# A change to a kernel

A Trainium2 kernel in raw Bass. Each change is traced through the code before it is run; then its result is given, and at the end why.

## The inputs

From the reference program:

~~~python
D_MODEL = 1024
BATCH = 1
SEQ = 1024
DEPTH = 1
DEC_BATCH = 8
DEC_SEQ = 1
PAST_LEN = 512
PAGE_SIZE = 128
N_HEADS = 8
HEAD_DIM = 64
D_ATTN = N_HEADS * HEAD_DIM
D_CONV = D_MODEL - D_ATTN
N_IDX_HEADS = 8
IDX_DIM = 64
TOPK_MAX = 256
CONV_WIDTH = 31
FFN_CONV_WIDTH = 3
D_FF = 2816
N_MEM = 256
MEM_HEADS = 4
MEM_HEAD_DIM = 64
D_MEM_ATTN = MEM_HEADS * MEM_HEAD_DIM
REL_BUCKETS = 32
REL_MAX_DIST = 128
Q_BLOCK = 128
D_IN = 3 * D_ATTN + N_IDX_HEADS * IDX_DIM + IDX_DIM + N_IDX_HEADS + 2 * D_CONV
RMS_EPS = 1e-6
LN_EPS = 1e-5
NEG_INF = -1e30
kernel_name = "hymba_dsa_conformer_convffn_decode_step"
~~~

The reference program's inputs, by name, type and shape:

~~~text
x_prompt: float32 [1, 1024, 1024]
x_sample: float32 [8, 1, 1024]
mem_prompt: float32 [1, 256, 1024]
cache_k: float32 [1, 40, 128, 8, 64]
cache_v: float32 [1, 40, 128, 8, 64]
cache_idx_k: float32 [1, 40, 128, 64]
page_table: int32 [8, 4]
cache_conv: float32 [1, 8, 30, 512]
cache_ffn: float32 [1, 8, 2, 5632]
cache_mem_k: float32 [1, 8, 256, 4, 64]
cache_mem_v: float32 [1, 8, 256, 4, 64]
rel_bias: float32 [32, 8]
norm_mix: float32 [1, 1024]
w_in: float32 [1, 1024, 3144]
conv_dw: float32 [1, 31, 512]
conv_db: float32 [1, 512]
conv_ln_g: float32 [1, 512]
conv_ln_b: float32 [1, 512]
w_o: float32 [1, 1024, 1024]
norm_mem_q: float32 [1, 1024]
norm_mem_kv: float32 [1, 1024]
w_cq: float32 [1, 1024, 256]
w_ckv: float32 [1, 1024, 512]
w_co: float32 [1, 256, 1024]
norm_ffn: float32 [1, 1024]
w_up: float32 [1, 1024, 5632]
ffn_dw: float32 [1, 3, 5632]
ffn_db: float32 [1, 5632]
w_down: float32 [1, 2816, 1024]
norm_final: float32 [1024]
~~~

## The kernel

This version passes the check below. Parts that the changes do not touch are left out, as marked.

~~~python
from contextlib import ExitStack
import numpy as np
import concourse.bass as bass
from concourse import mybir
F32 = mybir.dt.float32
F32R = mybir.dt.float32r
I32 = mybir.dt.int32
ALU = mybir.AluOpType
ACT = mybir.ActivationFunctionType
AX = mybir.AxisListType
P = 128
D = 1024
KT = D // P
S = 1024
NB = S // P
DB = 8
T = S + DB
CH = T // 3
NH = 8
DH = 64
DA = NH * DH
CT = DA // P
PAST = 512
NPG = PAST // P
TOPK = 256
TOPK_S = (PAST + 1) // 4
CW = 31
HALO = CW - 1
NM = 256
MH = 4
DFF = 2816
FT = DFF // P
NG = FT // 2
REPLACED = -3.4e38
CAUSAL = -3.0e38
NEG = -1e30
TAKEN = -3.35e38
NIN = 25
RMS_EPS, LN_EPS = 1e-6, 1e-5
R8 = 8 ** -0.5
def bucket(n):
    n = max(n, 0)
    if n < 16:
        return n
    return min(16 + int(np.float32(np.log(np.float32(n) / 16) / np.log(8.0) * 16)), 31)
def constants():
    toep = np.zeros((32, 384), np.float32)
# ... lines 48 to 54 left out
    same = (np.arange(64)[:, None] // 8 == np.arange(8)[None, :]).astype(np.float32)
    return {
        "c_ident": np.eye(P, dtype=np.float32), "c_toep": toep, "c_samp": samp, "c_causal": causal,
        "c_same": same, "c_sameT": np.ascontiguousarray(same.T),
    }
class Chain:
    def __init__(self, eng, sem):
        self.eng, self.sem, self.n = eng, sem, 0
    def link(self, ins):
        ins.then_inc(self.sem, 1)
        self.n = self.n + 1
        self.eng.wait_ge(self.sem, self.n)
def order_of_w_in():
    steps = [("slot", j) for j in range(5)] + [("ki", 0)]
    idx = [("idx", b) for b in range(2, NB)]
    for m in range(4):
        steps += [("slot", 5 + m), ("ktok", m)] + idx[:2]
        idx = idx[2:]
    for m in range(4):
        steps += [("slot", 9 + m), ("vtok", m)]
    steps += [("slot", 13 + m) for m in range(4)]
    steps += [("slot", 17 + m) for m in range(8)] + [("ctok", 0)]
    return steps
def aux_before(what, i=0):
    n = 0
    for kind, j in order_of_w_in():
        if (kind, j) == (what, i):
            return n
        n += {"slot": 0, "ki": 3, "ktok": 3, "vtok": 3, "ctok": 4}.get(kind, 8 * (1 + (j > 3)))
    return n
IN_SLOTS = ([("qi", m, 1536 + m * P, P) for m in range(4)] + [("kw", 0, 2048, 72)]
            + [("k", m, 512 + m * P, P) for m in range(4)] + [("v", m, 1024 + m * P, P) for m in range(4)]
            + [("q", m, m * P, P) for m in range(4)]
            + [x for m in range(4) for x in (("ga", m, 2120 + m * P, P), ("gb", m, 2632 + m * P, P))])
SLOT_CKV, SLOT_IN = 0, 4
SLOT_O = SLOT_IN + NIN
SLOT_CQ = SLOT_O + 8
SLOT_CO = SLOT_CQ + 2
SLOT_F = SLOT_CO + 2
SLOTS = SLOT_F + 6 * NG
def ffn_slot(r):
    if r < 4:
        return "up", 0, r
    if r >= 6 * NG - 2:
        return "down", NG - 1, r - (6 * NG - 2)
    g, q = divmod(r - 4, 6)
    return ("up", g + 1, q) if q < 4 else ("down", g, q - 4)
def up_tile(g, q):
    return 2 * g + q // 2 + (q % 2) * FT
def units_of(j):
    if j < SLOT_IN:
        return 1
    if j < SLOT_CO:
        return 3
    if j < SLOT_F:
        return 12
    r = j - SLOT_F
    if r < 4:
        return 3
    return 12 if r >= 6 * NG - 2 or (r - 4) % 6 >= 4 else 3
UNITS_TO = [sum(units_of(i) for i in range(j)) for j in range(SLOTS + 1)]
FFN0 = UNITS_TO[SLOT_F]
DOWN_END = [UNITS_TO[SLOT_F + r + 1] for r in range(6 * NG) if ffn_slot(r)[0] == "down" and ffn_slot(r)[2] == 1]
RES_AT = {1: 6, 2: 6 + 24, 3: 6 + 48 + 24 * NG - 24}
IDX_EXT = {b: P * (b + 1) for b in range(2, NB)}
IDX_AT = {b: sum(IDX_EXT[i] for i in range(2, b)) for b in range(2, NB)}
IDX_UNITS = [(b, h, f, min(512, IDX_EXT[b] - 512 * f)) for b in range(2, NB) for h in range(NH)
             for f in range(-(-IDX_EXT[b] // 512))]
IDX_AUX = [aux_before("idx", b) + sum(1 for x in IDX_UNITS[:n] if x[0] == b) + 1 for n, (b, _, _, _) in enumerate(IDX_UNITS)]
AUX_IN = aux_before("end")
ITEMS = [(b, h) for b in range(NB) for h in range(NH)]
N_ITEMS, N_LATE, N_PAGES = len(ITEMS), sum(1 for b, _ in ITEMS if b >= 4), DB * NPG
def build(nc, a, o):
    ctx = ExitStack()
    base = (nc.sbuf_base + 63) // 64 * 64
    class Region:
        def __init__(self, start, size):
            self.start, self.end, self.at = start, start + size, start
        def take(self, name, shape, dt=F32):
            n = int(np.prod(shape[1:])) * 4
            t = nc.alloc_sbuf_tensor_at(name, shape, dt, offset=self.at)
            self.at += (n + 31) // 32 * 32
            assert self.at <= self.end, (name, self.at - self.start, self.end - self.start)
            return t
        def again(self, skip=0):
            return Region(self.start + skip, self.end - self.start - skip)
    XB = KT * T * 4
    rc = Region(base, 14496)
    rw = Region(rc.end, 6 * 4096)
    rh = Region(rw.end, 2 * XB)
    rx = Region(rh.end, XB)
    rz = Region(rx.end, nc.sbuf_usable_end - rx.end)
    rxz = Region(rx.start, rz.end - rx.start)
    def sem(name):
        return ctx.enter_context(nc.semaphore(name))
    ident = rc.take("ident", [P, P])
    ones = rc.take("ones", [P, P])
    causal = rc.take("causal", [P, P])
    same = rc.take("same", [64, 8])
    sameT = rc.take("sameT", [8, 64])
    ptab = rc.take("ptab", [1, DB * NPG], I32)
    vec = rc.take("vec", [P, 52])
    cw = rc.take("cw", [P, CW * CT])
# ... lines 158 to 160 left out
    s8 = rc.take("s8", [P, 8])
# ... lines 162 to 170 left out
    ps = ctx.enter_context(nc.psum_tensor("ps", [P, 8, 512], F32))
# ... lines 172 to 196 left out
    rbt = rn.take("rbt", [32, NH])
    toep = rn.take("toep", [32, 384])
# ... lines 199 to 203 left out
    sc = r.take("sc", [P, sum(IDX_EXT.values())])
    u = r.take("u", [P, CT, HALO + S])
    kw = r.take("kw", [72, T])
    ki2 = r.take("ki2", [P, T])
    us = r.take("us", [P, CT, DB, CW])
    ksm = r.take("ksm", [DB, 2, DA])
    mid = r.at - rxz.start
    ga = r.take("ga", [P, T])
    gb = [r.take(f"gb{i}", [P, CH]) for i in range(2)]
    rr = [r.take(f"rr{i}", [P, 512]) for i in range(2)]
    kit = r.again(r.at - r.start).take("kit", [P, NB, DH])
    vT1 = r.take("vT1", [P, T])
    ks = [r.take(f"ks{i}", [P, NB, P]) for i in range(2)]
    r = rxz.again(mid)
    cpt = r.take("cpt", [HALO, DA])
    cst = r.take("cst", [DB, DA])
    r = rxz.again(mid + 4 * T + 8 * CH)
    ccr = r.take("ccr", [4 * HALO, 2, DA])
    kism = rc.take("kism", [DB, DH])
    rl = rh.again(XB + 4 * T * 4)
    y = rl.take("conv_sum", [P, CT, T])
    r = rxz.again(mid)
    lq = [r.take(f"ln_sq{i}", [P, T]) for i in range(2)]
    lr = r.take("ln_rstd", [P, T])
    lh = [r.take(f"ln_h{i}", [P, T]) for i in range(2)]
# ... lines 229 to 241 left out
    KEYS = PAST + 1
# ... lines 243 to 295 left out
    x_spill = nc.dram_tensor("x_spill", [P, KT * T], F32).ap()
    toep_d = nc.dram_tensor("toep_d", [P, NH * 384], F32).ap()
# ... lines 298 to 302 left out
    w_hi, w_lo, g_done = sem("w_hi"), sem("w_lo"), sem("g_done")
# ... lines 304 to 309 left out
    m_sq, m_ss, m_var, m_rstd, m_h, m_hi, m_lo = (sem("m_" + x) for x in ("sq", "ss", "var", "rstd", "h", "hi", "lo"))
    ckv_c, mkv_t, mkv_c = sem("ckv_c"), sem("mkv_t"), sem("mkv_c")
    mem_out = sem("mem_out")
    NPAR = 19
    in_c, aux_t, aux_c, ki_dup, ki_out = sem("in_c"), sem("aux_t"), sem("aux_c"), sem("ki_dup"), sem("ki_out")
    idx_c, gb_ok, u_ok = sem("idx_c"), sem("gb_ok"), sem("u_ok")
    kv_out = [sem(f"kv_out{i}") for i in range(2)]
    ksm_out, cc_in, conv_out = sem("ksm_out"), sem("cc_in"), sem("conv_out")
    tap, y_ok, ln_s, ln_c, ln_sq, ln_ss = (sem(x) for x in ("tap", "y_ok", "ln_s", "ln_c", "ln_sq", "ln_ss"))
    ln_var, ln_rstd, ln_h, ln_act, ln_hi, ln_lo = (sem(x) for x in ("ln_var", "ln_rstd", "ln_h", "ln_act", "ln_hi", "ln_lo"))
# ... lines 320 to 323 left out
    A = a
# ... lines 325 to 338 left out
    def pair(n):
        return ps[:, 2 * (n % 2):2 * (n % 2) + 2, :].rearrange("p a n -> p (a n)")
    def late(n):
        return sum(1 for b, _ in ITEMS[:n] if b >= 4)
    def slot_source(j):
        raw = wr[j % 2]
        tile8 = raw[:, :].rearrange("p (k n) -> p k n", n=P)
        tile2 = raw[:, :].rearrange("p (k n) -> p k n", n=512)
        rows = lambda w: w[0].rearrange("(k p) n -> p k n", p=P)
        if j < SLOT_IN:
            return rows(A["w_ckv"])[:, :, j * P:(j + 1) * P], tile8
        if j < SLOT_O:
            _, _, c0, n = IN_SLOTS[j - SLOT_IN]
            return rows(A["w_in"])[:, :, c0:c0 + n], tile8[:, :, 0:n]
        if j < SLOT_CQ:
            m = j - SLOT_O
            return rows(A["w_o"])[:, :, m * P:(m + 1) * P], tile8
        if j < SLOT_CO:
            m = j - SLOT_CQ
            return rows(A["w_cq"])[:, :, m * P:(m + 1) * P], tile8
        if j >= SLOT_F:
            kind, g, q = ffn_slot(j - SLOT_F)
            if kind == "up":
                m = up_tile(g, q)
                return rows(A["w_up"])[:, :, m * P:(m + 1) * P], tile8
            down = A["w_down"][0, 2 * P * g:2 * P * (g + 1), :].rearrange("(k p) n -> p k n", p=P)
            return down[:, :, q * 512:(q + 1) * 512], tile2
        m = j - SLOT_CO
        return rows(A["w_co"])[:, :, m * 512:(m + 1) * 512], tile2
    def w8(w, j):
        return w[j % 2][:, :].rearrange("p (k n) -> p k n", n=P)
    @block.sync
    def _(sp):
        sp.dma_start(xs[:, 0:4, :], A["x_prompt"][0, 0:512, :].rearrange("(t p) d -> p t d", p=P)).then_inc(x_in, 16)
        for t, src in ((ident, "c_ident"), (causal, "c_causal"), (same, "c_same"), (sameT, "c_sameT"),
                       (rbt, "rel_bias"), (toep, "c_toep")):
            sp.dma_start(t[:, :], A[src]).then_inc(par_in, 16)
        for i, n in enumerate(("norm_mix", "norm_mem_q", "norm_mem_kv", "norm_ffn")):
            sp.dma_start(prm[8 * i:8 * i + 8, :], A[n][0].rearrange("(r c) -> r c", c=P)).then_inc(par_in, 16)
# ... lines 378 to 389 left out
        sp.dma_start(x_spill, xT[:, :, :].rearrange("p k t -> p (k t)")).then_inc(spilled, 16)
        def load(j):
            if j >= 2:
                sp.wait_ge(w_lo, j - 1)
            src, dst = slot_source(j)
            sp.dma_start(dst, src).then_inc(w_raw[j % 2], 16)
        for j in range(SLOT_O):
            load(j)
        sp.wait_ge(idx_c, len(IDX_UNITS))
        sp.dma_start(ccr[:, :, :], A["cache_conv"][0].rearrange("(g b) j c -> (b j) g c", g=2)).then_inc(cc_in, 16)
        sp.dma_start(o["conv_sample"][0, :, 0:HALO - 1, :], A["cache_conv"][0, :, 1:HALO, :]).then_inc(conv_out, 16)
        load(SLOT_O)
        load(SLOT_O + 1)
        sp.wait_ge(ln_lo, CT)
        toeplitz = bass.AP(toep_d.tensor, P - 1, [[NH * 384 - 1, P], [384, NH], [1, 2 * P]])
        sp.dma_start(bt[:, :, :], toeplitz).then_inc(bt_in, 16)
# ... lines 406 to 408 left out
        sp.wait_ge(aT_lo, NB)
        sp.dma_start(srb1[:, :], A["rel_bias"]).then_inc(srb_in, 16)
        sp.dma_start(samp[:, :], A["c_samp"]).then_inc(srb_in, 16)
        def page(i):
            return sp.value_load(ptab[0:1, i:i + 1], min_val=0, max_val=A["cache_k"].shape[1] - 1)
        for i in range(DB * NPG):
            sp.dma_start(kip[:, i, :], A["cache_idx_k"][0, bass.ds(page(i), 1)].rearrange("a p d -> p (a d)")).then_inc(kip_in, 16)
        for i in range(DB * NPG):
            if i >= 4:
                sp.wait_ge(sk_t, i - 3)
            sp.dma_start(kpg[i % 4][:, :], A["cache_k"][0, bass.ds(page(i), 1)].rearrange("a p h d -> p (a h d)")).then_inc(kp_in[i % 4], 16)
        for b in range(DB):
            if b >= 2:
                sp.wait_ge(sv_t, b - 1)
            for q in range(NPG):
                sp.dma_start(vpg[b % 2][:, q, :], A["cache_v"][0, bass.ds(page(NPG * b + q), 1)].rearrange("a p h d -> p (a h d)")).then_inc(vp_in[b % 2], 16)
        sp.wait_ge(s_lo, 1)
        sp.dma_start(xT[:, :, :].rearrange("p k t -> p (k t)"), x_spill).then_inc(x_back, 16)
# ... lines 427 to 456 left out
    def _(pool):
# ... lines 458 to 460 left out
        def split(j):
            pool.wait_ge(w_raw[j % 2], 16 * (j // 2 + 1))
            if j >= 2:
                pool.wait_ge(g_done, UNITS_TO[j - 1])
            n = IN_SLOTS[j - SLOT_IN][3] if SLOT_IN <= j < SLOT_O else P
            view = lambda w: w[j % 2][:, :].rearrange("p (k n) -> p k n", n=P)[:, :, 0:n]
            pool.tensor_scalar(view(wh), view(wr), 1.0, 0.0, ALU.mult, ALU.add).then_inc(w_hi, 1)
            pool.wait_ge(w_hi, j + 1)
            pool.tensor_tensor(view(wl), view(wr), view(wh).bitcast(F32), ALU.subtract).then_inc(w_lo, 1)
        for j in range(SLOT_IN):
            split(j)
        def gate(m):
            for c in range(3):
                n = 3 * m + c
                t0, t1 = c * CH, min((c + 1) * CH, S)
                pool.wait_ge(gb_ok, n + 1)
                mm = pool.tensor_tensor(u[:, m, HALO + t0:HALO + t1], ga[:, t0:t1], gb[n % 2][:, 0:t1 - t0], ALU.mult)
                if c == 2:
                    mm = pool.tensor_tensor(us[:, m, :, HALO], ga[:, S:T], gb[n % 2][:, S - t0:CH], ALU.mult)
                mm.then_inc(u_ok, 1)
        for js in range(NIN):
            split(SLOT_IN + js)
            if js == 17:
                pool.memset(u[:, :, 0:HALO], 0.0)
            if js >= 20 and js % 2 == 0:
                gate((js - 20) // 2)
        gate(3)
        split(SLOT_O)
        split(SLOT_O + 1)
        pool.wait_ge(bt_in, 16)
        pool.tensor_tensor(bt[:, :, P:2 * P], bt[:, :, P:2 * P], causal[:, :].unsqueeze(1).to_broadcast([P, NH, P]),
                           ALU.add).then_inc(bt_ok, 1)
        pool.wait_ge(bt_ok, 1)
        for b in range(2, NB):
# ... lines 495 to 497 left out
            pool.tensor_tensor(nb[:, :, :], bt[:, :, :], near.unsqueeze(1).to_broadcast([P, NH, 2 * P]),
                               ALU.add).then_inc(nb_ok, 1)
        pool.wait_ge(aT_lo, NB)
        pool.memset(qbd[:, :, :, :], 0.0).then_inc(qbd_z, 1)
# ... lines 502 to 522 left out
    def _(act):
# ... lines 524 to 544 left out
        def squares(i):
            for k in range(KT):
                n = KT * i + k
                if n == 0:
                    act.wait_ge(xt_c, 2 * NB + 1)
                    act.wait_ge(toep_out, 16)
                if n >= 2:
                    act.wait_ge(n_acc, n - 1)
                if i:
                    act.wait_ge(res_c, RES_AT[i] + 3 * (k + 1))
                act.activation(nsq[n % 2][:, :], xT[:, k, :], ACT.Square).then_inc(n_sq, 1)
        def norm(i):
            if i < 3:
                squares(i)
            act.wait_ge(n_var, i + 1)
            act.activation(nr[:, :], nr[:, :], ACT.Sqrt).then_inc(n_rstd, 1)
        def norm_hi(i):
            for k in range(KT):
                act.wait_ge(n_h, KT * i + k + 1)
                act.activation(hh[:, k, :], nh_[k % 2][:, :], ACT.Copy).then_inc(n_hi, 1)
# ... lines 565 to 617 left out
        def aux(n):
            act.wait_ge(aux_t, n + 1)
            return ps[:, 6 + n % 2, :]
        def tokens_out(kv, m):
            nonlocal n_aux, n_ktok
            r, buf = n_ktok % 2, ks[n_ktok % 2]
            if n_ktok >= 2:
                act.wait_ge(kv_out[r], 16 * (n_ktok // 2))
            for g in range(2):
                act.activation(buf[:, 4 * g:4 * g + 4, :], aux(n_aux).rearrange("p (t n) -> p t n", t=4),
                               ACT.Copy).then_inc(aux_c, 1)
                n_aux += 1
            act.activation(ksm[:, kv, m * P:(m + 1) * P], aux(n_aux)[0:DB, 0:P], ACT.Copy).then_inc(aux_c, 1)
            n_aux += 1
            act.wait_ge(aux_c, n_aux)
            dst = o["v_prompt" if kv else "k_prompt"][0, 0].rearrange("(t p) h d -> p t (h d)", p=P)
            act.dma_start(dst[:, :, m * P:(m + 1) * P], buf[:, :, :]).then_inc(kv_out[r], 16)
            n_ktok += 1
        for kind, i in order_of_w_in():
# ... lines 637 to 648 left out
            elif kind == "ki":
                for g in range(3):
                    src = aux(n_aux)
                    if g < 2:
                        v4 = src.rearrange("p (t n) -> p t n", t=4)
                        act.activation(kit[:, 4 * g:4 * g + 4, :], v4[:, :, 0:DH], ACT.Copy)
                        act.activation(wj[:, 4 * g:4 * g + 4, :], v4[:, :, DH:72], ACT.Copy, scale=R8).then_inc(aux_c, 1)
                    else:
                        act.activation(kism[:, :], src[0:DB, 0:DH], ACT.Copy).then_inc(aux_c, 1)
                    n_aux += 1
                act.wait_ge(aux_c, n_aux)
                act.dma_start(o["idx_k_prompt"][0, 0].rearrange("(t p) d -> p t d", p=P), kit[:, :, :]).then_inc(ki_out, 16)
                act.dma_start(o["idx_k_sample"][0, :, 0, :], kism[:, :]).then_inc(ki_out, 16)
            elif kind == "idx":
                for n, (b, h, f, w) in enumerate(IDX_UNITS):
                    if b == i:
                        if n >= 2:
                            act.wait_ge(idx_c, n - 1)
                        act.activation(rr[n % 2][:, 0:w], aux(n_aux)[:, 0:w], ACT.Relu, scale=DH ** -0.5).then_inc(aux_c, 1)
                        n_aux += 1
            elif kind == "ktok":
                tokens_out(0, i)
            elif kind == "vtok":
                tokens_out(1, i)
            else:
                act.dma_start(o["k_sample"][0, :, 0].rearrange("b h d -> b (h d)"), ksm[:, 0, :]).then_inc(ksm_out, 16)
                act.dma_start(o["v_sample"][0, :, 0].rearrange("b h d -> b (h d)"), ksm[:, 1, :]).then_inc(ksm_out, 16)
                act.activation(cpt[:, :], aux(n_aux)[0:HALO, :], ACT.Copy).then_inc(aux_c, 1)
                act.activation(cst[:, :], aux(n_aux + 1)[0:DB, :], ACT.Copy).then_inc(aux_c, 1)
                n_aux += 2
                act.wait_ge(aux_c, n_aux)
                act.dma_start(o["conv_prompt"][0, 0], cpt[:, :]).then_inc(conv_out, 16)
                act.dma_start(o["conv_sample"][0, :, HALO - 1, :], cst[:, :]).then_inc(conv_out, 16)
                for g in range(2):
                    src = aux(n_aux)
                    for m in range(CT):
                        mm = act.activation(us[:, m, 4 * g:4 * g + 4, 0:HALO],
                                            src[:, m * 120:(m + 1) * 120].rearrange("p (b j) -> p b j", b=4), ACT.Copy)
                    mm.then_inc(aux_c, 1)
                    n_aux += 1
        act.activation(kws[:, :], kw[:, S:T], ACT.Copy)
        act.wait_ge(ksm_out, 32)
        act.wait_ge(conv_out, 48)
        for r in range(2):
            act.wait_ge(kv_out[r], 64)
        for m in range(CT):
            act.wait_ge(ln_c, m + 1)
            if m >= 2:
                act.wait_ge(ln_ss, m - 1)
            act.activation(lq[m % 2][:, :], y[:, m, :], ACT.Square).then_inc(ln_sq, 1)
        act.wait_ge(ln_var, 1)
        act.activation(lr[:, :], lr[:, :], ACT.Sqrt).then_inc(ln_rstd, 1)
        for m in range(CT):
            act.wait_ge(ln_h, m + 1)
            act.activation(lh[m % 2][:, :], lh[m % 2][:, :], ACT.Silu, scale=vec[:, 44 + m:45 + m],
                           bias=vec[:, 48 + m:49 + m]).then_inc(ln_act, 1)
            act.wait_ge(ln_act, m + 1)
            act.activation(hh[:, CT + m, :], lh[m % 2][:, :], ACT.Copy).then_inc(ln_hi, 1)
        for i in range(len(ITEMS) + 8):
            if i < len(ITEMS):
# ... lines 709 to 713 left out
                act.activation(row, row, ACT.Exp, bias=mx[:, i % 4, 2:3], scale=DH ** -0.5,
                               accum_out=rs[:, b % 2, h:h + 1]).then_inc(exp_ok, 1)
            if 2 <= i < len(ITEMS) + 2:
                n = i - 2
# ... lines 718 to 844 left out
    def _(dve):
# ... lines 846 to 877 left out
        def norm_lo(n):
            k = n % KT
            dve.wait_ge(n_hi, n + 1)
            dve.tensor_tensor(hl[:, k, :], nh_[k % 2][:, :], hh[:, k, :].bitcast(F32), ALU.subtract).then_inc(n_lo, 1)
# ... lines 882 to 897 left out
        for n, (b, h, f, w) in enumerate(IDX_UNITS):
            dst = sc[:, IDX_AT[b] + 512 * f:IDX_AT[b] + 512 * f + w]
            dve.wait_ge(aux_c, IDX_AUX[n])
            if h == 0:
                dve.tensor_scalar(dst, rr[n % 2][:, 0:w], wj[:, b, 0:1], None, ALU.mult).then_inc(idx_c, 1)
            else:
                dve.wait_ge(idx_c, n + 1 - (-(-IDX_EXT[b] // 512)))
                dve.scalar_tensor_tensor(out=dst, in0=rr[n % 2][:, 0:w], scalar=wj[:, b, h:h + 1], in1=dst,
                                         op0=ALU.mult, op1=ALU.add).then_inc(idx_c, 1)
        dve.wait_ge(idx_c, len(IDX_UNITS))
        for b in range(2, NB):
            diag = sc[:, IDX_AT[b] + P * b:IDX_AT[b] + P * (b + 1)]
            mm = dve.scalar_tensor_tensor(out=diag, in0=causal[:, :], scalar=CAUSAL / NEG, in1=diag, op0=ALU.mult, op1=ALU.add)
        self_.link(mm)
        for b in range(2, NB):
            row = sc[:, IDX_AT[b]:IDX_AT[b] + IDX_EXT[b]]
            for _ in range(TOPK // 8):
                self_.link(dve.max(s8[:, :], row))
                self_.link(dve.match_replace(row, s8[:, :], row, REPLACED))
            self_.link(dve.tensor_scalar(row, row, TAKEN, NEG, ALU.is_gt, ALU.mult))
        dve.wait_ge(u_ok, 3 * CT)
        dve.wait_ge(g_done, UNITS_TO[SLOT_O])
        for m in range(CT):
            dve.tensor_scalar(y[:, m, 0:S], u[:, m, 0:S], cw[:, m:m + 1], vec[:, 40 + m:41 + m], ALU.mult, ALU.add).then_inc(tap, 1)
        with dve.Fori(1, CW) as j:
            for m in range(CT):
                dve.wait_ge(tap, CT * j + (m + 1 - CT))
                dve.scalar_tensor_tensor(out=y[:, m, 0:S], in0=u[:, m, bass.ds(j, S)],
                                         scalar=cw[:, bass.ds(CT * j + m, 1)], in1=y[:, m, 0:S],
                                         op0=ALU.mult, op1=ALU.add).then_inc(tap, 1)
        dve.wait_ge(aux_c, AUX_IN)
        taps = cw[:, :].rearrange("p (j m) -> p m j", m=CT)
        for m in range(CT):
            mm = dve.tensor_tensor(us[:, m, :, :], us[:, m, :, :], taps[:, m, :].unsqueeze(1).to_broadcast([P, DB, CW]), ALU.mult)
        self_.link(mm)
        for m in range(CT):
            mm = dve.tensor_reduce(usr[:, m, :], us[:, m, :, :], AX.X, ALU.add)
        self_.link(mm)
        for m in range(CT):
            mm = dve.tensor_scalar(y[:, m, S:T], usr[:, m, :], vec[:, 40 + m:41 + m], None, ALU.add)
        mm.then_inc(y_ok, 1)
        c3 = lambda x: x.rearrange("p (c n) -> p c n", c=3)
        dve.wait_ge(ln_s, 1)
        dve.wait_ge(y_ok, 1)
        dve.wait_ge(tap, CT * CW)
        for m in range(CT):
            dve.scalar_tensor_tensor(out=c3(y[:, m, :]), in0=ps[:, 0:3, 0:CH], scalar=-1.0 / DA, in1=c3(y[:, m, :]),
                                     op0=ALU.mult, op1=ALU.add).then_inc(ln_c, 1)
        dve.wait_ge(ln_ss, CT)
        self_.link(dve.tensor_scalar(c3(lr[:, :]), ps[:, 3:6, 0:CH], 1.0 / DA, LN_EPS, ALU.mult, ALU.add))
        dve.reciprocal(lr[:, :], lr[:, :]).then_inc(ln_var, 1)
        dve.wait_ge(ln_rstd, 1)
        def ln_low(m):
            dve.wait_ge(ln_hi, m + 1)
            dve.tensor_tensor(hl[:, CT + m, :], lh[m % 2][:, :], hh[:, CT + m, :].bitcast(F32), ALU.subtract).then_inc(ln_lo, 1)
        for m in range(CT):
            if m >= 2:
                dve.wait_ge(ln_lo, m - 1)
            dve.tensor_tensor(lh[m % 2][:, :], y[:, m, :], lr[:, :], ALU.mult).then_inc(ln_h, 1)
            if m >= 1:
                ln_low(m - 1)
        dve.wait_ge(ln_h, CT)
        ln_low(CT - 1)
        for i in range(len(ITEMS) + 9):
            if i < len(ITEMS):
# ... lines 963 to 971 left out
                if h == 0:
                    dve.wait_ge(nb_ok, b - 1) if b >= 2 else dve.wait_ge(bt_ok, 1)
                add = nb[:, h, :] if b >= 2 else bt[:, h, P * (1 - b):2 * P]
                ins = dve.tensor_tensor_reduce(out=lg[i % 2][:, k0:ext], in0=pair(i)[:, k0:ext], in1=add, scale=1.0, scalar=CAUSAL,
# ... lines 976 to 1015 left out
        for _ in range(TOPK_S // 8):
# ... lines 1017 to 1023 left out
        self_.link(dve.tensor_tensor_reduce(out=sself[:, :], in0=ps[0:64, 3, 0:8], in1=same[:, :], scale=1.0, scalar=0.0,
                                            op0=ALU.mult, op1=ALU.add, accum_out=ssm[:, 1:2]))
# ... lines 1026 to 1041 left out
        def add_to_x(m, unit, bank, count):
            for c in range(3):
                cols = slice(c * CH, (c + 1) * CH)
                dve.wait_ge(g_done, unit + c + 1)
                dve.tensor_tensor(xT[:, m, cols], xT[:, m, cols], ps[:, bank + c, 0:CH], ALU.add).then_inc(res_c, 1)
# ... lines 1047 to 1109 left out
        def down(g, half, unit0):
            for m in range(4 * half, 4 * half + 4):
                for c in range(3):
                    n = 3 * m + c
                    cols = slice(c * CH, (c + 1) * CH)
                    dve.wait_ge(g_done, unit0 + n + 1)
                    dve.wait_ge(res_c, 6 + 48 + 24 * g + n)
                    dve.tensor_tensor(xT[:, m, cols], xT[:, m, cols], ps[:, 6 + n % 2, 0:CH], ALU.add).then_inc(res_c, 1)
# ... lines 1118 to 1139 left out
    def _(pe):
        def tr(out, in_):
            n = in_.shape[0]
            q = in_.start_partition() if callable(in_.start_partition) else in_.start_partition
            return pe.transpose(out, in_, ident[q:q + n, q:q + n])
        def gemm(out, j, m0, m, ktiles, hi, lo, width=P):
            view = lambda w: w[j % 2][:, :].rearrange("p (k n) -> p k n", n=width)
            for k in range(ktiles):
                for q, (w, x) in enumerate(((wh, hi), (wh, lo), (wl, hi))):
                    mm = pe.matmul(out, view(w)[:, k, m0:m0 + m], x(k), start=(k == 0 and q == 0),
                                   stop=(k == ktiles - 1 and q == 2))
            return mm
# ... lines 1152 to 1204 left out
        def norm_sum(i):
            pe.wait_ge(n_acc, KT * (i + 1))
            for c in range(3):
                mm = pe.matmul(ps[:, c, 0:CH], ones[:, :], nr[:, c * CH:(c + 1) * CH], start=True, stop=True)
            mm.then_inc(n_ss, 1)
        norm_sum(0)
        n_aux = 0
        def aux():
            nonlocal n_aux
            if n_aux >= 2:
                pe.wait_ge(aux_c, n_aux - 1)
            n_aux += 1
            return ps[:, 6 + (n_aux - 1) % 2, :]
        def in_slot(js):
            kind, m, _, cols = IN_SLOTS[js]
            j = SLOT_IN + js
            pe.wait_ge(w_lo, j + 1)
            for c in range(3):
                if js >= 2:
                    pe.wait_ge(in_c, 3 * js + c - 5)
                out = ps[0:cols, 3 * (js % 2) + c, 0:CH]
                at = slice(c * CH, (c + 1) * CH)
                gemm(out, j, 0, cols, KT, lambda k: hh[:, k, at], lambda k: hl[:, k, at]).then_inc(g_done, 1)
        def tokens(src):
            for g in range(2):
                bank = aux()
                for q in range(4):
                    t = 4 * g + q
                    mm = tr(bank[:, q * P:q * P + src.shape[0]], src[:, t * P:(t + 1) * P])
                mm.then_inc(aux_t, 1)
            tr(aux()[0:DB, 0:src.shape[0]], src[:, S:T]).then_inc(aux_t, 1)
        pe.wait_ge(mkv_c, 4)
        pe.wait_ge(n_lo, KT)
        pe.wait_ge(n_var, 1)
        for kind, i in order_of_w_in():
            if kind == "slot":
                in_slot(i)
            elif kind == "ki":
                pe.wait_ge(in_c, 15)
                tokens(kw[:, :])
            elif kind == "idx":
# ... lines 1246 to 1253 left out
            elif kind == "ktok":
                pe.wait_ge(in_c, 3 * (5 + i) + 3)
                tokens(kT_[:, i, :])
            elif kind == "vtok":
                pe.wait_ge(in_c, 3 * (9 + i) + 3)
                tokens(vT1[:, :])
            else:
                pe.wait_ge(u_ok, 12)
# ... lines 1262 to 1272 left out
                    for m in range(CT):
                        mm = tr(bank[:, m * 120:(m + 1) * 120], ccr[:, g, m * P:(m + 1) * P])
                    mm.then_inc(aux_t, 1)
        pe.wait_ge(tap, CT * CW)
        pe.wait_ge(y_ok, 1)
        for c in range(3):
            for m in range(CT):
                mm = pe.matmul(ps[:, c, 0:CH], ones[:, :], y[:, m, c * CH:(c + 1) * CH], start=(m == 0), stop=(m == CT - 1))
        mm.then_inc(ln_s, 1)
        for m in range(CT):
            pe.wait_ge(ln_sq, m + 1)
            for c in range(3):
                mm = pe.matmul(ps[:, 3 + c, 0:CH], ones[:, :], lq[m % 2][:, c * CH:(c + 1) * CH], start=(m == 0), stop=(m == CT - 1))
            mm.then_inc(ln_ss, 1)
        pe.wait_ge(ln_var, 1)
        pe.wait_ge(aux_c, AUX_IN)
        for i in range(len(ITEMS) + 13):
            if i < len(ITEMS):
# ... lines 1291 to 1339 left out
        def combine(n):
            pe.wait_ge(si_r, n + 1)
            pe.matmul(ps[0:DB, 5, :], wsel[:, n, :], rsm[n % 2][:, 0:PAST], start=(n == 0), stop=(n == DB - 1))
            pe.matmul(ps[0:DB, 6, 0:1], wsel[:, n, :], rsm[n % 2][:, PAST:KEYS], start=(n == 0), stop=(n == DB - 1)).then_inc(si_w, 1)
# ... lines 1344 to 1494 left out
        def up(g, slot0):
            for q in range(4):
                pe.wait_ge(w_lo, slot0 + (q + 1))
                for c in range(3):
                    at = slice(c * CH, (c + 1) * CH)
                    pe.wait_ge(f_c, 12 * g + (3 * q + c + 1))
                    gemm(ps[:, 3 * (q % 2) + c, 0:CH], SLOT_F + q, 0, P, KT, lambda k: hh[:, k, at], lambda k: hl[:, k, at]).then_inc(g_done, 1)
        def down(g, slot0, e):
            pe.wait_ge(glo, 2 * g + 2)
            for n in range(24):
                m, c = divmod(n, 3)
                at = slice(c * CH, (c + 1) * CH)
                if n % 12 == 0:
                    pe.wait_ge(w_lo, slot0 + (m // 4 + 1))
                pe.wait_ge(res_c, 24 * g + (6 + 48 - 1 + n))
                gemm(ps[:, 6 + n % 2, 0:CH], SLOT_F + m // 4, m % 4 * P, P, 2, lambda k: gh[e][:, k, at], lambda k: gl[e][:, k, at], 512).then_inc(g_done, 1)
# ... lines 1511 to 1538 left out
_INS = ["x_prompt", "x_sample", "mem_prompt", "cache_k", "cache_v", "cache_idx_k", "page_table", "cache_conv",
# ... lines 1540 to 1542 left out
_OUTS = [("y_prompt", (1, S, D)), ("y_sample", (DB, 1, D)), ("k_prompt", (1, 1, S, NH, DH)),
# ... lines 1544 to 1547 left out
def kernel(**inputs):
# ... lines 1549 to 1552 left out
    for name, x in [(n, inputs[n]) for n in _INS] + sorted(constants().items()):
        x = np.ascontiguousarray(x)
        arrays[f"in_{name}"] = x
        a[name] = nc.dram_tensor(f"in_{name}", x.shape, mybir.dt.from_np(x.dtype), kind="ExternalInput").ap()
    for name, shape in _OUTS:
        o[name] = nc.dram_tensor(f"out_{name}", shape, F32, kind="ExternalOutput").ap()
# ... lines 1559 to 1562 left out
~~~

## The check

Each version is built for the chip and then run in the instruction-level simulator with its race detector on. The run must end, and the outputs must be finite and agree with the reference within bounds. A version can fail by a data race, a semaphore race, a deadlock, NaN or inf, wrong values, a read of memory that it has not written, or a refusal by the build. The simulator fills memory that was never written with NaN and refuses most reads of bytes that still belong to an earlier tile.

## Change 1, to the kernel above

~~~diff
--- before.py
+++ after.py
@@ -5,6 +5,8 @@
 F32 = mybir.dt.float32
 F32R = mybir.dt.float32r
 I32 = mybir.dt.int32
+U8 = mybir.dt.uint8
+BF16 = mybir.dt.bfloat16
 ALU = mybir.AluOpType
 ACT = mybir.ActivationFunctionType
 AX = mybir.AxisListType
@@ -55,7 +57,7 @@
     same = (np.arange(64)[:, None] // 8 == np.arange(8)[None, :]).astype(np.float32)
     return {
         "c_ident": np.eye(P, dtype=np.float32), "c_toep": toep, "c_samp": samp, "c_causal": causal,
-        "c_same": same, "c_sameT": np.ascontiguousarray(same.T),
+        "c_bits": np.tile(2 ** np.arange(30, -1, -1, dtype=np.int32), (P, 1)), "c_same": same, "c_sameT": np.ascontiguousarray(same.T),
     }
 class Chain:
     def __init__(self, eng, sem):
@@ -70,10 +72,10 @@
     for m in range(4):
         steps += [("slot", 5 + m), ("ktok", m)] + idx[:2]
         idx = idx[2:]
+    steps += [("slot", 9 + m) for m in range(8)]
     for m in range(4):
-        steps += [("slot", 9 + m), ("vtok", m)]
-    steps += [("slot", 13 + m) for m in range(4)]
-    steps += [("slot", 17 + m) for m in range(8)] + [("ctok", 0)]
+        steps += [("slot", 17 + m), ("vtok", m)] + ([("ctok", 0)] if m == 1 else [])
+    steps += [("slot", 21 + m) for m in range(4)]
     return steps
 def aux_before(what, i=0):
     n = 0
@@ -83,9 +85,9 @@
         n += {"slot": 0, "ki": 3, "ktok": 3, "vtok": 3, "ctok": 4}.get(kind, 8 * (1 + (j > 3)))
     return n
 IN_SLOTS = ([("qi", m, 1536 + m * P, P) for m in range(4)] + [("kw", 0, 2048, 72)]
-            + [("k", m, 512 + m * P, P) for m in range(4)] + [("v", m, 1024 + m * P, P) for m in range(4)]
-            + [("q", m, m * P, P) for m in range(4)]
-            + [x for m in range(4) for x in (("ga", m, 2120 + m * P, P), ("gb", m, 2632 + m * P, P))])
+            + [("k", m, 512 + m * P, P) for m in range(4)]
+            + [x for m in range(4) for x in (("ga", m, 2120 + m * P, P), ("gb", m, 2632 + m * P, P))]
+            + [("v", m, 1024 + m * P, P) for m in range(4)] + [("q", m, m * P, P) for m in range(4)])
 SLOT_CKV, SLOT_IN = 0, 4
 SLOT_O = SLOT_IN + NIN
 SLOT_CQ = SLOT_O + 8
@@ -122,6 +124,8 @@
              for f in range(-(-IDX_EXT[b] // 512))]
 IDX_AUX = [aux_before("idx", b) + sum(1 for x in IDX_UNITS[:n] if x[0] == b) + 1 for n, (b, _, _, _) in enumerate(IDX_UNITS)]
 AUX_IN = aux_before("end")
+AUX_CONV = aux_before("ctok") + 4
+BIG = range(2, NB)
 ITEMS = [(b, h) for b in range(NB) for h in range(NH)]
 N_ITEMS, N_LATE, N_PAGES = len(ITEMS), sum(1 for b, _ in ITEMS if b >= 4), DB * NPG
 def build(nc, a, o):
@@ -131,7 +135,7 @@
         def __init__(self, start, size):
             self.start, self.end, self.at = start, start + size, start
         def take(self, name, shape, dt=F32):
-            n = int(np.prod(shape[1:])) * 4
+            n = int(np.prod(shape[1:])) * (1 if dt == U8 else 2 if dt == BF16 else 4)
             t = nc.alloc_sbuf_tensor_at(name, shape, dt, offset=self.at)
             self.at += (n + 31) // 32 * 32
             assert self.at <= self.end, (name, self.at - self.start, self.end - self.start)
@@ -139,7 +143,7 @@
         def again(self, skip=0):
             return Region(self.start + skip, self.end - self.start - skip)
     XB = KT * T * 4
-    rc = Region(base, 14496)
+    rc = Region(base, 14464)
     rw = Region(rc.end, 6 * 4096)
     rh = Region(rw.end, 2 * XB)
     rx = Region(rh.end, XB)
@@ -204,6 +208,7 @@
     sc = r.take("sc", [P, sum(IDX_EXT.values())])
     u = r.take("u", [P, CT, HALO + S])
     kw = r.take("kw", [72, T])
+    ki2_at = r.at - rxz.start
     ki2 = r.take("ki2", [P, T])
     us = r.take("us", [P, CT, DB, CW])
     ksm = r.take("ksm", [DB, 2, DA])
@@ -211,7 +216,9 @@
     ga = r.take("ga", [P, T])
     gb = [r.take(f"gb{i}", [P, CH]) for i in range(2)]
     rr = [r.take(f"rr{i}", [P, 512]) for i in range(2)]
-    kit = r.again(r.at - r.start).take("kit", [P, NB, DH])
+    r4 = r.again(r.at - r.start)
+    kit = r4.take("kit", [P, NB, DH])
+    kism = r4.take("kism", [DB, DH])
     vT1 = r.take("vT1", [P, T])
     ks = [r.take(f"ks{i}", [P, NB, P]) for i in range(2)]
     r = rxz.again(mid)
@@ -219,9 +226,23 @@
     cst = r.take("cst", [DB, DA])
     r = rxz.again(mid + 4 * T + 8 * CH)
     ccr = r.take("ccr", [4 * HALO, 2, DA])
-    kism = rc.take("kism", [DB, DH])
-    rl = rh.again(XB + 4 * T * 4)
-    y = rl.take("conv_sum", [P, CT, T])
+    r = rxz.again(ki2_at)
+    hits = r.take("hits", [P, 3840], U8)
+    HIT_AT = {7: 0, 6: 1024, 5: 1920, 4: 2688, 3: 3328, 2: 0}
+    th = r.take("th", [P, 6])
+    cand = r.take("th_cand", [P, 6])
+    cnt = r.take("th_count", [P, 6])
+    keep = r.take("th_keep", [P, 6])
+    sign = r.take("th_sign", [P, 6])
+    less = r.take("th_less", [P, 6])
+    bits = rc.take("th_bits", [P, 31], I32)
+    r = rxz.again(mid)
+    rank = r.take("tie_rank", [P, S])
+    tie = r.take("tie", [P, S], BF16)
+    over = r.take("over", [P, S], BF16)
+    y = u
+    r = rxz.again(mid)
+    yt = [r.take(f"conv_sum{i}", [P, S]) for i in range(2)]
     r = rxz.again(mid)
     lq = [r.take(f"ln_sq{i}", [P, T]) for i in range(2)]
     lr = r.take("ln_rstd", [P, T])
@@ -310,7 +331,8 @@
     m_sq, m_ss, m_var, m_rstd, m_h, m_hi, m_lo = (sem("m_" + x) for x in ("sq", "ss", "var", "rstd", "h", "hi", "lo"))
     ckv_c, mkv_t, mkv_c = sem("ckv_c"), sem("mkv_t"), sem("mkv_c")
     mem_out = sem("mem_out")
-    NPAR = 19
+    NPAR = 20
+    th_cand, th_cnt, th_keep, th_set = sem("th_cand_ok"), sem("th_counted"), sem("th_keep_ok"), sem("th_set")
     in_c, aux_t, aux_c, ki_dup, ki_out = sem("in_c"), sem("aux_t"), sem("aux_c"), sem("ki_dup"), sem("ki_out")
     idx_c, gb_ok, u_ok = sem("idx_c"), sem("gb_ok"), sem("u_ok")
     kv_out = [sem(f"kv_out{i}") for i in range(2)]
@@ -371,7 +393,7 @@
     def _(sp):
         sp.dma_start(xs[:, 0:4, :], A["x_prompt"][0, 0:512, :].rearrange("(t p) d -> p t d", p=P)).then_inc(x_in, 16)
         for t, src in ((ident, "c_ident"), (causal, "c_causal"), (same, "c_same"), (sameT, "c_sameT"),
-                       (rbt, "rel_bias"), (toep, "c_toep")):
+                       (bits, "c_bits"), (rbt, "rel_bias"), (toep, "c_toep")):
             sp.dma_start(t[:, :], A[src]).then_inc(par_in, 16)
         for i, n in enumerate(("norm_mix", "norm_mem_q", "norm_mem_kv", "norm_ffn")):
             sp.dma_start(prm[8 * i:8 * i + 8, :], A[n][0].rearrange("(r c) -> r c", c=P)).then_inc(par_in, 16)
@@ -393,13 +415,13 @@
                 sp.wait_ge(w_lo, j - 1)
             src, dst = slot_source(j)
             sp.dma_start(dst, src).then_inc(w_raw[j % 2], 16)
-        for j in range(SLOT_O):
+        for j in range(SLOT_IN + 17):
             load(j)
         sp.wait_ge(idx_c, len(IDX_UNITS))
         sp.dma_start(ccr[:, :, :], A["cache_conv"][0].rearrange("(g b) j c -> (b j) g c", g=2)).then_inc(cc_in, 16)
         sp.dma_start(o["conv_sample"][0, :, 0:HALO - 1, :], A["cache_conv"][0, :, 1:HALO, :]).then_inc(conv_out, 16)
-        load(SLOT_O)
-        load(SLOT_O + 1)
+        for j in range(SLOT_IN + 17, SLOT_O + 2):
+            load(j)
         sp.wait_ge(ln_lo, CT)
         toeplitz = bass.AP(toep_d.tensor, P - 1, [[NH * 384 - 1, P], [384, NH], [1, 2 * P]])
         sp.dma_start(bt[:, :, :], toeplitz).then_inc(bt_in, 16)
@@ -480,11 +502,10 @@
                 mm.then_inc(u_ok, 1)
         for js in range(NIN):
             split(SLOT_IN + js)
-            if js == 17:
+            if js == 9:
                 pool.memset(u[:, :, 0:HALO], 0.0)
-            if js >= 20 and js % 2 == 0:
-                gate((js - 20) // 2)
-        gate(3)
+            if 12 <= js <= 18 and js % 2 == 0:
+                gate((js - 12) // 2)
         split(SLOT_O)
         split(SLOT_O + 1)
         pool.wait_ge(bt_in, 16)
@@ -695,7 +716,7 @@
             act.wait_ge(ln_c, m + 1)
             if m >= 2:
                 act.wait_ge(ln_ss, m - 1)
-            act.activation(lq[m % 2][:, :], y[:, m, :], ACT.Square).then_inc(ln_sq, 1)
+            act.activation(lq[m % 2][:, :], y[:, m, 0:T], ACT.Square).then_inc(ln_sq, 1)
         act.wait_ge(ln_var, 1)
         act.activation(lr[:, :], lr[:, :], ACT.Sqrt).then_inc(ln_rstd, 1)
         for m in range(CT):
@@ -909,23 +930,81 @@
             diag = sc[:, IDX_AT[b] + P * b:IDX_AT[b] + P * (b + 1)]
             mm = dve.scalar_tensor_tensor(out=diag, in0=causal[:, :], scalar=CAUSAL / NEG, in1=diag, op0=ALU.mult, op1=ALU.add)
         self_.link(mm)
-        for b in range(2, NB):
-            row = sc[:, IDX_AT[b]:IDX_AT[b] + IDX_EXT[b]]
-            for _ in range(TOPK // 8):
-                self_.link(dve.max(s8[:, :], row))
-                self_.link(dve.match_replace(row, s8[:, :], row, REPLACED))
-            self_.link(dve.tensor_scalar(row, row, TAKEN, NEG, ALU.is_gt, ALU.mult))
+        row = lambda b: sc[:, IDX_AT[b]:IDX_AT[b] + IDX_EXT[b]]
+        hit = lambda b: hits[:, HIT_AT[b]:HIT_AT[b] + IDX_EXT[b]]
+        col = lambda x, b: x[:, b - 2:b - 1]
+        for n, b in enumerate(BIG[::-1]):
+            if b == 2:
+                dve.wait_ge(th_cnt, 1)
+            dve.tensor_scalar(hit(b), row(b), 0.0, float(-TOPK), ALU.is_ge, ALU.add, accum_out=col(cnt, b)).then_inc(th_cnt, 1)
+        dve.tensor_scalar(th[:, :], ident[:, 0:6], 0.0, None, ALU.mult).then_inc(th_set, 2)
+        dve.wait_ge(th_cnt, 6)
+        self_.link(dve.tensor_scalar(keep[:, :], cnt[:, :], 0.0, None, ALU.is_ge))
+        for b in BIG:
+            ext = IDX_EXT[b]
+            dve.tensor_scalar(col(less, b), col(keep, b), float(ext - 2 * TOPK + 1), float(TOPK - 1 - ext), ALU.mult, ALU.add)
+        self_.link(dve.tensor_scalar(sign[:, :], keep[:, :], 2.0, -1.0, ALU.mult, ALU.add))
+        for b in BIG:
+            ins = dve.tensor_scalar(row(b), row(b), col(sign, b), None, ALU.mult)
+        self_.link(ins)
+        groups = ((7, 6), (5, 4, 3, 2))
+        part = lambda x, g: x[:, 4:6] if g == 0 else x[:, 0:4]
+        with dve.Fori(0, 31) as i:
+            for g in range(2):
+                dve.wait_ge(th_set, 2 * i + (g + 1))
+                dve.tensor_scalar(part(cand, g).bitcast(I32), part(th, g).bitcast(I32), bits[:, bass.ds(i, 1)], None,
+                                  ALU.bitwise_or).then_inc(th_cand, 1)
+            for g in range(2):
+                dve.wait_ge(th_cand, 2 * i + (g + 1))
+                for b in groups[g]:
+                    if b == 2:
+                        dve.wait_ge(th_cnt, 6 * i + 7)
+                    dve.tensor_scalar(hit(b), row(b), col(cand, b), col(less, b), ALU.is_ge, ALU.add,
+                                      accum_out=col(cnt, b)).then_inc(th_cnt, 1)
+            for g in range(2):
+                dve.wait_ge(th_cnt, 6 * i + (6 + (2, 6)[g]))
+                dve.scalar_tensor_tensor(out=part(keep, g), in0=part(cnt, g), scalar=0.0, in1=part(cand, g),
+                                         op0=ALU.is_ge, op1=ALU.mult).then_inc(th_keep, 1)
+            for g in range(2):
+                dve.wait_ge(th_keep, 2 * i + (g + 1))
+                dve.tensor_tensor(part(th, g), part(th, g), part(keep, g), ALU.max).then_inc(th_set, 1)
+        dve.wait_ge(th_set, 64)
+        self_.link(dve.tensor_tensor(th[:, :], th[:, :], sign[:, :], ALU.mult))
+        for b in BIG:
+            ins = dve.tensor_scalar(row(b), row(b), col(sign, b), None, ALU.mult)
+        self_.link(ins)
         dve.wait_ge(u_ok, 3 * CT)
-        dve.wait_ge(g_done, UNITS_TO[SLOT_O])
-        for m in range(CT):
-            dve.tensor_scalar(y[:, m, 0:S], u[:, m, 0:S], cw[:, m:m + 1], vec[:, 40 + m:41 + m], ALU.mult, ALU.add).then_inc(tap, 1)
-        with dve.Fori(1, CW) as j:
-            for m in range(CT):
-                dve.wait_ge(tap, CT * j + (m + 1 - CT))
-                dve.scalar_tensor_tensor(out=y[:, m, 0:S], in0=u[:, m, bass.ds(j, S)],
-                                         scalar=cw[:, bass.ds(CT * j + m, 1)], in1=y[:, m, 0:S],
+        dve.wait_ge(aux_c, AUX_CONV)
+        for b in BIG:
+            n = IDX_EXT[b]
+            dve.tensor_scalar(tie[:, 0:n], row(b), col(th, b), None, ALU.is_equal)
+            self_.link(dve.tensor_scalar(over[:, 0:n], row(b), col(th, b), float(-TOPK), ALU.is_gt, ALU.add, accum_out=col(cnt, b)))
+            dve.tensor_scalar(col(keep, b), col(cnt, b), -1.0, None, ALU.mult)
+            self_.link(dve.tensor_tensor_scan(rank[:, 0:n], ones[:, 0:1].to_broadcast([P, n]), tie[:, 0:n], 0.0, ALU.mult, ALU.add))
+            self_.link(dve.scalar_tensor_tensor(out=rank[:, 0:n], in0=rank[:, 0:n], scalar=col(keep, b), in1=tie[:, 0:n],
+                                                op0=ALU.is_le, op1=ALU.mult))
+            self_.link(dve.scalar_tensor_tensor(out=row(b), in0=rank[:, 0:n], scalar=-1.0, in1=over[:, 0:n],
+                                                op0=ALU.add, op1=ALU.add))
+            self_.link(dve.tensor_scalar(row(b), row(b), -NEG, None, ALU.mult))
+        for pr in range(2):
+            for e in range(2):
+                m = 2 * pr + e
+                if pr:
+                    dve.wait_ge(tap, 2 * CW - 1 + e)
+                dve.tensor_scalar(yt[e][:, :], u[:, m, HALO:HALO + S], cw[:, CT * HALO + m:CT * HALO + m + 1],
+                                  vec[:, 40 + m:41 + m], ALU.mult, ALU.add).then_inc(tap, 1)
+            with dve.Fori(1, HALO) as j:
+                for e in range(2):
+                    m = 2 * pr + e
+                    dve.wait_ge(tap, 2 * j + (2 * CW * pr + e - 1))
+                    dve.scalar_tensor_tensor(out=yt[e][:, :], in0=u[:, m, bass.ds(j, S)],
+                                             scalar=cw[:, bass.ds(CT * j + m, 1)], in1=yt[e][:, :],
+                                             op0=ALU.mult, op1=ALU.add).then_inc(tap, 1)
+            for e in range(2):
+                m = 2 * pr + e
+                dve.wait_ge(tap, 2 * CW * pr + 2 * (CW - 1) - 1 + e)
+                dve.scalar_tensor_tensor(out=y[:, m, 0:S], in0=u[:, m, 0:S], scalar=cw[:, m:m + 1], in1=yt[e][:, :],
                                          op0=ALU.mult, op1=ALU.add).then_inc(tap, 1)
-        dve.wait_ge(aux_c, AUX_IN)
         taps = cw[:, :].rearrange("p (j m) -> p m j", m=CT)
         for m in range(CT):
             mm = dve.tensor_tensor(us[:, m, :, :], us[:, m, :, :], taps[:, m, :].unsqueeze(1).to_broadcast([P, DB, CW]), ALU.mult)
@@ -933,6 +1012,7 @@
         for m in range(CT):
             mm = dve.tensor_reduce(usr[:, m, :], us[:, m, :, :], AX.X, ALU.add)
         self_.link(mm)
+        dve.wait_ge(tap, CT * CW)
         for m in range(CT):
             mm = dve.tensor_scalar(y[:, m, S:T], usr[:, m, :], vec[:, 40 + m:41 + m], None, ALU.add)
         mm.then_inc(y_ok, 1)
@@ -941,7 +1021,7 @@
         dve.wait_ge(y_ok, 1)
         dve.wait_ge(tap, CT * CW)
         for m in range(CT):
-            dve.scalar_tensor_tensor(out=c3(y[:, m, :]), in0=ps[:, 0:3, 0:CH], scalar=-1.0 / DA, in1=c3(y[:, m, :]),
+            dve.scalar_tensor_tensor(out=c3(y[:, m, 0:T]), in0=ps[:, 0:3, 0:CH], scalar=-1.0 / DA, in1=c3(y[:, m, 0:T]),
                                      op0=ALU.mult, op1=ALU.add).then_inc(ln_c, 1)
         dve.wait_ge(ln_ss, CT)
         self_.link(dve.tensor_scalar(c3(lr[:, :]), ps[:, 3:6, 0:CH], 1.0 / DA, LN_EPS, ALU.mult, ALU.add))
@@ -953,7 +1033,7 @@
         for m in range(CT):
             if m >= 2:
                 dve.wait_ge(ln_lo, m - 1)
-            dve.tensor_tensor(lh[m % 2][:, :], y[:, m, :], lr[:, :], ALU.mult).then_inc(ln_h, 1)
+            dve.tensor_tensor(lh[m % 2][:, :], y[:, m, 0:T], lr[:, :], ALU.mult).then_inc(ln_h, 1)
             if m >= 1:
                 ln_low(m - 1)
         dve.wait_ge(ln_h, CT)
@@ -1255,7 +1335,7 @@
                 pe.wait_ge(in_c, 3 * (5 + i) + 3)
                 tokens(kT_[:, i, :])
             elif kind == "vtok":
-                pe.wait_ge(in_c, 3 * (9 + i) + 3)
+                pe.wait_ge(in_c, 3 * (17 + i) + 3)
                 tokens(vT1[:, :])
             else:
                 pe.wait_ge(u_ok, 12)
~~~

### Trace

1. The diff, in order.
- U8 and BF16 are added, and the "c_bits" constant appears.
- `order_of_w_in` and `IN_SLOTS` move the ga/gb slots to 9..16, v to 17..20 and q to 21..24. `("ctok", 0)` now follows vtok 1.
- AUX_CONV and BIG are added. `take` gets byte sizes, and rc shrinks by 32 bytes.
- kism moves behind kit. hits, th, cand, cnt, keep, sign and less lie on ki2. bits is in rc.
- rank, tie and over lie at `mid`. y becomes u, and yt lies at `mid`.
- NPAR becomes 20, and th_* semaphores are added.
- SP loads are split at SLOT_IN + 17. The Pool gates come earlier.
- lq, LN and lh read `y[:, m, 0:T]`.
- DVE replaces the top-k with a 31-step bit search plus tie ranking, and the convolution with two pair loops.
- PE's vtok waits on 17 + i.

2. Slot numbers. Four qi, kw and four k fill 0..8. The interleaved ga/gb fill 9..16, v 17..20 and q 21..24. `steps += [("slot", 9 + m) for m in range(8)]` covers 9..16, the vtok loop covers 17..20 and the last line 21..24, in ascending order. `pe.wait_ge(in_c, 3 * (17 + i) + 3)` matches v. Pool gates at js 12, 14, 16, 18 handle m 0..3, each after the split of its ga/gb slots. The memset at js 9 precedes the first gate. These agree.

3. SP order. Loads through SLOT_IN+16 finish the ga/gb slots, then `sp.wait_ge(idx_c, len(IDX_UNITS))`. Index work sits in the order before slot 9, so its producers need none of the later loads. No cycle appears in the printed lines.

4. rc space. kism (256 bytes) leaves and bits (31 words, 124 bytes padded to 128) enters. The net is 128 bytes less, against a region 32 bytes smaller. It closes.

5. Search buffers. hits takes 3840 bytes and six 32-byte tiles follow, making 4032, inside ki2's 4128. ki2 belongs to the index products, which are over once every idx_c has counted. hits for b=7 is 0..1024, 6 ends at 1920, 5 at 2688, 4 at 3328, 3 at 3840. b=2 shares bytes 0..256 with 7, and waits `th_cnt, 1` first and `6 * i + 7` in the loop. At i=0 that is 7, met after the six initial counts by b=7; at i=30 it is 187, the first count of that trip. It closes.

6. Search semaphores. th_set begins at 2, and trip i waits 2i+1 and 2i+2. After trip 30 it holds 2+62 = 64, as `dve.wait_ge(th_set, 64)` asks. th_cand is 2i+1, 2i+2. th_cnt in trip i waits 6i+8 and 6i+12; the last is 192 = 6+31*6. keep likewise is 62. All agree.

7. Does ctok's new place suit the ACT code that serves it? The ACT `else` branch is unchanged and begins with `act.dma_start(o["k_sample"]...ksm[:, 0, :])` and `act.dma_start(o["v_sample"][0, :, 0]..., ksm[:, 1, :]).then_inc(ksm_out, 16)`. The v half of ksm is written by `act.activation(ksm[:, kv, m * P:(m + 1) * P], ...)` inside `tokens_out(1, m)`. The order is now vtok 0, vtok 1, ctok, vtok 2, vtok 3. When the DMA is issued, columns 0..255 hold v and columns 256..511 do not. vtok 2 then writes 256..383 and vtok 3 writes 384..511 while the DMA may still be reading.

8. Could a wait order that read before the vtok 2 write? `act.wait_ge(ksm_out, 32)` comes only after the whole loop. Inside the loop ACT waits on aux_t, aux_c and kv_out, none of which the v_sample DMA increments. The Trainium skill's DMA page says that only the full increment of a DMA's semaphore means all its data has landed; issue from the ACT queue is not completion. So the DMA read and the later ACT write of ksm are unordered on every schedule: a data race. The data sent would also be stale, so v_sample would be wrong for heads 4..7.

9. Would that early read touch never-written bytes? ksm lies some 46 KB past sc's start, in an area that earlier phases (the rn region among them) reuse; the lines that place them are left out. This stays open, so NaN is possible but not shown.

10. The rank buffer. rank takes mid..mid+4096, and cpt mid..mid+2048 with cst mid+2048..mid+4096. ACT issues `conv_prompt` from cpt and `conv_sample` from cst with conv_out. DVE waits only `u_ok, 3 * CT` and `aux_c, AUX_CONV`, then writes `tie` and, by `tensor_tensor_scan(rank[:, 0:n], ...)`, rank. Do the last two aux_c increments cover the DMAs? They show ACT passed the issue and copied the ccr transposes, not that the DMAs finished reading. Only ACT waits `conv_out, 48`, after its loop. The write is a second unordered access, on partitions 0..29 for cpt and 0..7 for cst.

11. ccr overlaps over's end, since rr starts at mid+6880. Its readers are PE transposes, complete once ACT's aux_c reaches AUX_CONV. That closes. So does u as y: u's tail transposes are evacuated before AUX_CONV, and `y[:, m, S:T]` waits `tap, CT * CW`.

12. Convolution counts. Each pair adds 2 + 58 + 2 = 62 taps, and two give 124 = CT*CW. At pr=0, j=1, e=0 the wait is 1; at j=29, e=1 it is 58; the last taps wait 59 and 60. At pr=1 the start waits 61 and 62, and j=1, e=0 waits 63. It closes.

13. kism shares vT1's bytes at +2048. Its DMA increments ki_out, but the line that guards the vT1 write is left out, so nothing is concluded.

14. Weighing. Two DMA reads have buffers rewritten with no completion wait: ksm by ACT at vtok 2, and cpt/cst by DVE's rank. Both hold on every schedule as missing order. The stale v_sample would show only at comparison, and NaN depends on left-out lines. The forecast is that the race detector stops it with a data race.

Verdict before the run: it fails with a data race (chance of passing: 4 in 100).

### Result

The version read memory that it had not written, or went out of bounds.

~~~text
RuntimeError: Attempt to read data for sbuf tensor ksm_103 (id: 60) accessed memory that's potentially conflicting with
  - cfr_91 (line 139, 
~~~

## Trying a fix

Steps 7 and 9: `ksm_103` is the v_sample source, and part of its columns 256..511 likely still belongs to `cfr_91`; the message is cut after line 139. That DMA must follow vtok 3. Step 10 needs a `conv_out` wait, and PE needs `in_c` at 75 before reusing banks 0..2.

~~~diff
--- before.py
+++ after.py
@@ -694,5 +694,4 @@
             else:
                 act.dma_start(o["k_sample"][0, :, 0].rearrange("b h d -> b (h d)"), ksm[:, 0, :]).then_inc(ksm_out, 16)
-                act.dma_start(o["v_sample"][0, :, 0].rearrange("b h d -> b (h d)"), ksm[:, 1, :]).then_inc(ksm_out, 16)
                 act.activation(cpt[:, :], aux(n_aux)[0:HALO, :], ACT.Copy).then_inc(aux_c, 1)
                 act.activation(cst[:, :], aux(n_aux + 1)[0:DB, :], ACT.Copy).then_inc(aux_c, 1)
@@ -709,4 +708,5 @@
                     n_aux += 1
         act.activation(kws[:, :], kw[:, S:T], ACT.Copy)
+        act.dma_start(o["v_sample"][0, :, 0].rearrange("b h d -> b (h d)"), ksm[:, 1, :]).then_inc(ksm_out, 16)
         act.wait_ge(ksm_out, 32)
         act.wait_ge(conv_out, 48)
@@ -976,4 +976,5 @@
         dve.wait_ge(u_ok, 3 * CT)
         dve.wait_ge(aux_c, AUX_CONV)
+        dve.wait_ge(conv_out, 48)
         for b in BIG:
             n = IDX_EXT[b]
@@ -1354,4 +1355,5 @@
                         mm = tr(bank[:, m * 120:(m + 1) * 120], ccr[:, g, m * P:(m + 1) * P])
                     mm.then_inc(aux_t, 1)
+        pe.wait_ge(in_c, 3 * NIN)
         pe.wait_ge(tap, CT * CW)
         pe.wait_ge(y_ok, 1)
~~~

After vtok 3, `tokens_out` has waited for every `ksm` copy, so v_sample is complete; `ksm_out` still totals 32. Three DMAs give `conv_out` 48, ordering `rank` after the cpt and cst reads. The last ctok no longer implies slot 24's evacuation, so `in_c` 75 protects banks 0..2. No added wait forms a printed cycle. Left-out guards for `vT1`, `kism` and early `u`, and the count semantics, remain risks, but a pass is more likely. Chance of passing: 73 in 100.

The patched version passed the check.

The run confirms that the patched version passes; it was not run on a chip. The patch cures the refused read. The `conv_out` and `in_c` waits were not tested alone, so neither is proven necessary. `conv_out` at 48 also makes DVE wait for SP's DRAM copy of conv_sample, which touches neither cpt nor cst. The v_sample DMA now follows ACT's whole step list, where a place after vtok 3 would be enough. The guards for `vT1`, `kism` and early `u` are in left-out lines, so for them only the pass speaks, not the printed code.

## Why change 1 failed

The rule is the check's: most reads of bytes that still belong to an earlier tile are refused, and this DMA's read of `ksm` was one of them. In the passing kernel `ctok` came last, after every vtok, which protected both reads of ksm. That place also put PE's last slots under `aux_c` at AUX_IN, and no DVE write reused cpt's bytes before ACT's `conv_out` wait.

A chip would be harmed too: the code sends half of v_sample, heads 4 to 7, before it is computed (not run on a chip).

The trace in hindsight. Step 7 found the lines and the columns; the ranking failed. Step 8 made the later vtok 2 write the fault, "a data race", and step 9 left the early read open as "NaN is possible but not shown". The stated check decides it without cfr's placement: unwritten bytes under ksm's name are either NaN or an earlier tile's, and that read is issued before the vtok 2 write it would race with. So step 14's "would show only at comparison" is false too: the read itself is refused.

Step 10's second fault, cpt and cst overwritten by `rank` (`tie` begins at mid+4096, past both), is likely real, but no run met it alone. The third hunk orders it, so the patched version does not have it.

Step 5 has one wrong number: `IDX_EXT[2]` is 384, so b=2 shares bytes 0..384 with b=7, not 0..256; its conclusion about the waits stands. Step 8's list of ACT's waits inside the loop is incomplete: the index branch also waits on `idx_c`, and the slot branch is left out. The v_sample DMA does not increment `idx_c` either, so the missing order stands.

No step visited PE after the loop. Slots 21..24 now follow `ctok`, so its place no longer shows that they are evacuated. Slot 24's own last wait is in_c 69 of 75, and without the fourth hunk the layer-norm sums write its banks with waits only on `tap` and `y_ok`. This gap is likely too, not run alone.

To carry over. When a step list is reordered, check that every buffer a moved step sends out whole has had all its pieces written by then; if the missing piece has never been written in that buffer, it is met as an unwritten read before any race with its later write. Check too what later code took for granted from the step that used to come last.
